# A change to a kernel

A Trainium2 kernel in Tile. Each change is traced through the code before it is run; then its result is given, and at the end why.

## The inputs

From the reference program:

~~~python
D_MODEL = 1024
BATCH = 1
SEQ = 1024
DEPTH = 2
PLE_DIM = 256
N_EVEN = (DEPTH + 1) // 2
N_ODD = DEPTH // 2
SSD_HEADS = 16
SSD_HEAD_DIM = 64
SSD_INNER = SSD_HEADS * SSD_HEAD_DIM
SSD_GROUPS = 2
SSD_HPG = SSD_HEADS // SSD_GROUPS
SSD_STATE = 128
SSD_CONV = 4
SSD_CHUNK = 128
SSD_XBC = SSD_INNER + 2 * SSD_GROUPS * SSD_STATE
SC_DIM = 1024
SC_CONV = 3
MIX_IN = SSD_INNER + SSD_XBC + SSD_HEADS + 3 * SC_DIM
MIX_OUT = SSD_INNER + SC_DIM
ATTN_HEADS = 16
ATTN_KV_HEADS = 4
ATTN_GROUP = ATTN_HEADS // ATTN_KV_HEADS
ATTN_HEAD_DIM = 64
WINDOW = 128
ATTN_BLOCK = 128
QKV_DIM = (ATTN_HEADS + 2 * ATTN_KV_HEADS) * ATTN_HEAD_DIM
D_FF = ((8 * D_MODEL + 3 * 256 - 1) // (3 * 256)) * 256
ALPHA = (2 * DEPTH) ** 0.25
BETA = (8 * DEPTH) ** -0.25
LN_EPS = 1e-5
RMS_EPS = 1e-5
kernel_name = 'hybrid_ssd_shortconv_swa_deepnorm'
~~~

The reference program's inputs, by name, type and shape:

~~~text
x: float32 [1, 1024, 1024]
p: float32 [2, 1, 1024, 256]
w_in_mix: float32 [1, 1024, 5648]
ssd_conv_w: float32 [1, 4, 1536]
ssd_conv_b: float32 [1, 1536]
ssd_dt_bias: float32 [1, 16]
ssd_a_log: float32 [1, 16]
ssd_d: float32 [1, 16]
ssd_norm_w: float32 [1, 1024]
sc_conv_w: float32 [1, 3, 1024]
w_out_mix: float32 [1, 2048, 1024]
w_qkv: float32 [1, 1024, 1536]
b_qkv: float32 [1, 1536]
attn_sinks: float32 [1, 16]
w_o: float32 [1, 1024, 1024]
b_o: float32 [1, 1024]
ln_mix_g: float32 [2, 1024]
ln_mix_b: float32 [2, 1024]
w_ffn_gate: float32 [2, 1024, 2816]
w_ffn_up: float32 [2, 1024, 2816]
w_ffn_down: float32 [2, 2816, 1024]
ln_ffn_g: float32 [2, 1024]
ln_ffn_b: float32 [2, 1024]
w_ple: float32 [2, 256, 1024]
w_ple_gate: float32 [2, 1024, 1024]
b_ple_gate: float32 [2, 1024]
~~~

## The kernel

This version passes the check below. Parts that the changes do not touch are left out, as marked.

~~~python
from contextlib import ExitStack
import concourse.bass as bass
import concourse.tile as tile
from concourse import mybir
from concourse._compat import with_exitstack
F32 = mybir.dt.float32
F32R = mybir.dt.float32r
AF = mybir.ActivationFunctionType
ALU = mybir.AluOpType
AX = mybir.AxisListType
PSUM = bass.MemoryType.PSUM
P = 128
NT = 1024
HB = 512
KT = 8
MT = 8
LAG = 4
PLAG = 6
NFF = 22
NCH = 8
ALPHA = 4.0 ** 0.25
EPS = 1e-5
NEG = -1.0e30
_VEC = [("conv_w", 48), ("conv_b", 12), ("ssd_d", 8), ("norm_w", 8), ("sc_w", 24), ("b_q", 8), ("b_k", 2), ("b_o", 8),
        ("ln_mix_g", 16), ("ln_mix_b", 16), ("ln_ffn_g", 16), ("ln_ffn_b", 16), ("b_ple", 16)]
VC = {}
# ... lines 27 to 30 left out
NVEC = _n
RC = {"dt_bias": 0, "a_log": 16, "sinks": 32, "b_v": 48}
NROW = 48 + 256
@with_exitstack
def trunk(ctx: ExitStack, tc: tile.TileContext, xT, pT, w_in, w_dt, w_out, w_q, w_k, w_v, w_o, w_gate, w_up, w_down,
          w_pg, w_p, vecs, rows, consts, sel, out, dbg=None):
    nc = tc.nc
    V = nc.vector
    G = nc.gpsimd
    A = nc.scalar
    T = nc.tensor
    cpool = ctx.enter_context(tc.tile_pool(name="cpool", bufs=1))
    xpool = ctx.enter_context(tc.tile_pool(name="xpool", bufs=16))
    wpool = ctx.enter_context(tc.tile_pool(name="wpool", bufs=3))
    spool = ctx.enter_context(tc.tile_pool(name="spool", bufs=2))
    room = {}
    def open_rooms(*names):
        for n in names:
            c = ExitStack()
            kw = {"space": PSUM} if n.startswith("ps") else {"side": "right"}
            room[n] = c, c.enter_context(tc.tile_pool(name="room_" + n, bufs=8 if n == "r" else 1, reuse_waits="tile", **kw))
    def close_rooms(*names):
        for n in names:
            room.pop(n)[0].close()
    def pool(stack, name, bufs=1, side=None):
        return stack.enter_context(tc.tile_pool(name=name, bufs=bufs, side=side, reuse_waits="tile"))
    def bank(tag, name):
        if "ps8" in room:
            return room["ps8"][1].tile([P, HB], F32, tag="ps", name=name, bufs=8)
        return room["ps"][1].tile([P, HB], F32, tag=tag, name=name, bufs={"g": 2, "c": 1, "a": 3, "b": 2}[tag])
    gtags, gcount = ["g", "g", "c"], [0]
    cst = cpool.tile([P, 640], F32, name="cst")
    ident, tri, mask, ones = cst[:, 0:128], cst[:, 128:256], cst[:, 256:512], cst[:, 512:640]
    vec = cpool.tile([P, NVEC], F32, name="vec")
    row = cpool.tile([P, NROW], F32, name="row")
    mean = cpool.tile([P, P], F32, name="mean")
    mean_r = cpool.tile([P, P], F32R, name="mean_r")
    eps = cpool.tile([P, 1], F32, name="eps")
    V.memset(eps, EPS)
    cen = row[:, 0:32]
    def vcol(name, i):
        c = VC[name] + i
        return vec[:, c:c + 1]
    def hs(H):
        return slice(H * HB, (H + 1) * HB)
    def f4(pool, name, tag="f"):
        return (pool or room["r"][1]).tile([P, NT], F32, tag=tag, name=name)
    open_rooms("r", "ps")
    def x4(name, pool=None, tag="x"):
        return (pool or xpool).tile([P, 2, HB], F32R, tag=tag, name=name)
    def gps(name="g"):
        gcount[0] += 1
        return bank(gtags[gcount[0] % len(gtags)], name)
    def split(X, src, lo_eng=None):
        A.copy(X[:, 0, :], src)
        (lo_eng or V).tensor_sub(X[:, 1, :], src, X[:, 0, :].bitcast(F32))
    count = [0]
    wpools = [wpool]
    lo_eng = [V, G]
    def unit(ap, parts=1, at=None):
        k = count[0]
        count[0] += 1
        with tc.high_priority() if k >= 5 else ExitStack():
            st = spool.tile([P, KT, P], F32, tag="st", name="st")
            if at is None:
                wpools.append(wpools.pop(0))
            W = (at or wpools[-1]).tile([P, 2, KT, P], F32R, tag="w", name="W")
            for i in range(parts):
                ks = slice(i * KT // parts, (i + 1) * KT // parts)
                nc.sync.dma_start(st[:, ks], ap[:, ks])
                A.copy(W[:, 0, ks], st[:, ks])
                lo_eng[k % len(lo_eng)].tensor_sub(W[:, 1, ks], st[:, ks], W[:, 0, ks].bitcast(F32))
        return W
    def mm3(ps, W, i, X, first, last):
        T.matmul(ps, W[:, 0, i, :], X[:, 0, :], start=first, stop=False)
        T.matmul(ps, W[:, 0, i, :], X[:, 1, :], start=False, stop=False)
        T.matmul(ps, W[:, 1, i, :], X[:, 0, :], start=False, stop=last)
    def col(W, X, H, ps=None):
        ps = ps or gps()
        for i in range(KT):
            mm3(ps, W, i, X[i][H], i == 0, i == KT - 1)
        return ps
    def stt(out, in0, scalar, in1, op0, op1, eng=None):
        return (eng or V).scalar_tensor_tensor(out=out, in0=in0, scalar=scalar, in1=in1, op0=op0, op1=op1)
    def lag_order(n, lag):
        seq = []
        for i in range(n + lag):
            if i < n:
                seq.append((i, 0))
            if i >= lag:
                seq.append((i - lag, 1))
        return seq
    def dump(name, aps):
        if dbg is not None and name in dbg:
            for i, a in enumerate(aps):
                nc.sync.dma_start(dbg[name][i], a)
    class Norm:
        def __init__(self, pool, r, dst, g, b, base, X, new=None, centered=False):
            self.new, self.centered = new, centered
            self.pool, self.r, self.dst, self.g, self.b, self.base, self.X = pool, r, dst, g, b, base, X
            self.s, self.piv, self.q = {}, {}, {}
        def square(self, H, m):
            rm = self.r[m][:, hs(H)]
            if m == 0:
                self.q[H] = self.pool.tile([P, HB], F32, tag="lnq", name="lnq", bufs=2)
                A.activation(self.q[H], rm, AF.Square)
            else:
                sq = self.pool.tile([P, HB], F32, tag="lnt", name="lnt", bufs=2)
                A.activation(sq, rm, AF.Square)
                V.tensor_add(self.q[H], self.q[H], sq)
        def add(self, H, m):
            r, h = self.r, hs(H)
            if self.centered:
                return self.square(H, m)
            if m == 0:
                self.s[H] = self.pool.tile([P, HB], F32, tag="lns", name="lns", bufs=2)
            elif m == 1:
                V.tensor_add(self.s[H], r[0][:, h], r[1][:, h])
            elif m <= 3:
                V.tensor_add(self.s[H], self.s[H], r[m][:, h])
            if m == 3:
                sr = self.pool.tile([P, HB], F32R, tag="lnt", name="lnr", bufs=2)
                A.copy(sr, self.s[H])
                pp = bank("b", "lnp")
                T.matmul(pp, mean_r, sr, start=True, stop=True)
                self.piv[H] = pp
                stt(self.s[H], pp, -4.0, self.s[H], ALU.mult, ALU.add)
                for j in range(4):
                    V.tensor_sub(r[j][:, h], r[j][:, h], pp)
                    self.square(H, j)
            elif m > 3:
                V.tensor_sub(r[m][:, h], r[m][:, h], self.piv[H])
                self.square(H, m)
                V.tensor_add(self.s[H], self.s[H], r[m][:, h])
        def finish(self, H):
            r, h, X, dst = self.r, hs(H), self.X, self.dst
            rs = bank("a", "lnw")
            if self.centered:
                T.matmul(rs, mean, self.q[H], start=True, stop=True)
                sd = self.q[H]
                A.activation(sd, rs, AF.Sqrt, bias=eps)
                V.reciprocal(out=rs, in_=sd)
                return self.scale(H, rs)
            dl = bank("a", "lnd")
            T.matmul(dl, mean, self.s[H], start=True, stop=True)
            T.matmul(rs, mean, self.q[H], start=True, stop=True)
            d2 = self.pool.tile([P, HB], F32, tag="lnt", name="lnt", bufs=2)
            A.activation(d2, dl, AF.Square)
            sd = self.q[H]
            V.tensor_tensor(out=sd, in0=rs, in1=d2, op=ALU.subtract)
            A.activation(sd, sd, AF.Sqrt, bias=eps)
            for j in range(KT):
                V.tensor_sub(r[j][:, h], r[j][:, h], dl)
                if j == 3:
                    V.reciprocal(out=rs, in_=sd)
            self.scale(H, rs)
        def scale(self, H, rs):
            r, h, X, dst = self.r, hs(H), self.X, self.dst
            for j in range(KT):
                if dst[j] is None:
                    dst[j] = f4(None, f"r{j}")
                stt(r[j][:, h], r[j][:, h], vcol(self.g, self.base + j), rs, ALU.mult, ALU.mult)
                A.activation(dst[j][:, h], r[j][:, h], AF.Identity, bias=vcol(self.b, self.base + j))
                X[j][H] = self.new(j, H) if self.new else x4(f"x{j}{H}")
                split(X[j][H], dst[j][:, h], G if j % 2 == 0 else V)
    B11, B21, B22, T1, T3, T4, T2 = range(7)
    NPAIR = NFF // 2 - 1
    def ffn_half(w, H, X, sg, hC, means=None):
        wg, wu, f = w
        if means is None:
            pg = col(wg, X, H)
        else:
            pg, pm = gps(), bank("b", "xm")
            for i in range(KT):
                mm3(pg, wg, i, X[i][H], i == 0, i == KT - 1)
                for l in range(2):
                    T.matmul(pm, mean_r, X[i][H][:, l, :], start=i == l == 0, stop=i == KT - 1 and l == 1)
            xm, xmd = means
            A.activation(xm, pm, AF.Copy, scale=0.5)
            nc.gpsimd.dma_start(xmd[H], xm)
        with tc.high_priority():
            A.activation(sg, pg, AF.Silu)
        pu = col(wu, X, H)
        with tc.high_priority():
            V.tensor_tensor(out=sg, in0=sg, in1=pu, op=ALU.mult)
            nc.sync.dma_start(hC[H, f], sg)
    def ffn_first(layer, X, tp, norm, extra):
        hC = tc.dram_tile([2, 2, P, HB], F32, name=f"hC{layer}")
        xmd = tc.dram_tile([2, P, HB], F32, name=f"xm{layer}")
        wpools[:] = [wpool]
        w = [(unit(w_gate[layer, 0]), unit(w_up[layer, 0]), 0),
             (unit(w_gate[layer, 1]), unit(w_up[layer, 1], at=extra[0]), 1)]
        for i in range(2):
            ffn_half(w[i], 0, X, tp.tile([P, HB], F32, tag="sg", name="sg"), hC,
                     (tp.tile([P, HB], F32, tag="sg", name="xm"), xmd) if i == 0 else None)
            if i == 0:
                norm.finish(1)
        return w, hC, xmd, extra
    def ffn(layer, first, X, r, X2):
        w01, hC, xmd, (wq, cq) = first
        hT = tc.dram_tile([7, NPAIR, P, HB], F32, name=f"hT{layer}")
        xs = tc.dram_tile([KT, P, NT], F32, name=f"xs{layer}")
        c1 = ExitStack()
        f1 = pool(c1, "f1")
        ta = pool(c1, "ta", bufs=3)
        tb = pool(c1, "tb", bufs=4)
        def two(pl, name, tag="T"):
            return pl.tile([P, 2, 2, HB], F32R, tag=tag, name=name)
        def f2(name):
            return f1.tile([P, HB], F32, tag="s1", name=name, bufs=3)
        for w in w01:
            ffn_half(w, 1, X, f2("sg"), hC, (f2("xm"), xmd) if w is w01[0] else None)
        def centres(f):
            t = wq.tile([P, 2, KT, P], F32, tag="w", name="dc")
            nc.gpsimd.dma_start(t, w_down[layer, f:f + 2].rearrange("f p k c -> p f k c"))
            yield
            for i in range(2):
                A.activation(t[:, i], t[:, i], AF.Identity, scale=-1.0 / 1024.0, accum_out=cen[:, f + i:f + i + 1])
            if f:
                V.tensor_add(cen[:, NFF + f // 2 - 1:NFF + f // 2], cen[:, f:f + 1], cen[:, f + 1:f + 2])
        Ta, Tb = [], []
        for k in range(4):
            a, b = r[k], r[4 + k]
            nc.sync.dma_start(xs[k], a)
            nc.sync.dma_start(xs[4 + k], b)
        for k in range(4):
            a, b = r[k], r[4 + k]
            h0, h1 = slice(0, HB), slice(HB, NT)
            V.tensor_sub(a[:, h0], a[:, h1], a[:, h0])
            V.tensor_sub(a[:, h1], b[:, h1], a[:, h1])
            V.tensor_sub(b[:, h1], b[:, h1], a[:, h0])
            V.tensor_sub(b[:, h0], b[:, h0], b[:, h1])
            for src, pl, to, eng in ((b, tb, Tb, V), (a, ta, Ta, G)):
                if pl is ta and k == 3:
                    t = [x4(f"T{k}{i}") for i in range(2)]
                    for i in range(2):
                        split(t[i], src[:, hs(i)], eng)
                    to.append(t)
                    continue
                t = two(pl, f"T{k}")
                sv = src.rearrange("p (b n) -> p b n", b=2)
                A.copy(t[:, :, 0, :], sv)
                eng.tensor_sub(t[:, :, 1, :], sv, t[:, :, 0, :].bitcast(F32))
                to.append((t[:, 0], t[:, 1]))
        Bv = {B11: [X[k][0] for k in range(4)], B21: [X[4 + k][0] for k in range(4)], B22: [X[4 + k][1] for k in range(4)],
              T1: [t[0] for t in Ta], T3: [t[1] for t in Ta], T4: [t[0] for t in Tb], T2: [t[1] for t in Tb]}
        def cast_sub(W, src, eng=None):
            A.copy(W[:, 0], src)
            (eng or V).tensor_sub(W[:, 1], src, W[:, 0].bitcast(F32))
        def weights(ap0, ap1):
            with tc.high_priority():
                a = spool.tile([P, KT, P], F32, tag="st", name="st")
                nc.sync.dma_start(a, ap0)
                b = spool.tile([P, KT, P], F32, tag="st", name="st")
                nc.sync.dma_start(b, ap1)
                def w8(name):
                    return wpool.tile([P, 2, KT, P], F32R, tag="w", name=name)
                lo, hi = slice(0, 4), slice(4, 8)
                wA = w8("wA")
                cast_sub(wA, a)
                s1 = f2("s1").rearrange("p (k m) -> p k m", m=P)
                V.tensor_add(s1, b[:, lo], b[:, hi])
                V.tensor_sub(b[:, lo], a[:, lo], b[:, lo])
                V.tensor_sub(a[:, lo], s1, a[:, lo])
                V.tensor_sub(a[:, hi], a[:, hi], a[:, lo])
                wS = w8("wS")
                cast_sub(wS, a)
                wU = x4("wU", f1, "hc").rearrange("p l (k m) -> p l k m", m=P)
                cast_sub(wU, s1)
                wV = w8("wV")
                cast_sub(wV, b)
            return {B11: (wA, 0), B21: (wA, 4), T2: (wS, 0), B22: (wS, 4), T1: (wU, 0), T3: (wV, 0), T4: (wV, 4)}
        def prod(ps, Ws, which, first):
            W, o = Ws[which]
            for k in range(4):
                x = Bv[which][k]
                for j, (l, xl) in enumerate(((0, 0), (0, 1), (1, 0))):
                    T.matmul(ps, W[:, l, o + k, :], x[:, xl, :], start=first and k == 0 and j == 0, stop=k == 3 and j == 2,
                             skip_group_check=True)
        def seven(Ws, kind):
            c1_, c2_ = f4(None, "c1"), f4(None, "c2")
            h0, h1 = slice(0, HB), slice(HB, NT)
            def hp(f, *a, **k):
                with tc.high_priority():
                    f(*a, **k)
            x, y, z = bank("a", "px"), bank("a", "py"), bank("a", "pz")
            prod(x, Ws, B11, True)
            hp(A.copy, c1_[:, h0], x)
            prod(y, Ws, B21, True)
            hp(V.tensor_add, c1_[:, h0], c1_[:, h0], y)
            prod(x, Ws, T2, False)
            hp(A.copy, c1_[:, h1], x)
            prod(z, Ws, T1, True)
            hp(A.copy, c2_[:, h1], z)
            prod(x, Ws, T3, False)
            hp(V.tensor_add, c2_[:, h1], c2_[:, h1], x)
            if kind == "swap":
                prod(x, Ws, T4, False)
                prod(z, Ws, B22, False)
            else:
                prod(z, Ws, B22, False)
            hp(V.tensor_add, c1_[:, h1], c1_[:, h1], z)
            if kind != "swap":
                prod(x, Ws, T4, False)
            return c1_, c2_, x
        def load_t(src):
            t = f4(xpool, "tf", "x").rearrange("p (b n) -> p b n", b=2)
            nc.gpsimd.dma_start(t, src.rearrange("b p n -> p b n"))
            return t
        cs = centres(0)
        for q in range(NPAIR):
            f = 2 * q + 2
            h0, h1 = slice(0, HB), slice(HB, NT)
            cs = centres(f) if q else cs
            next(cs)
            g1, g2, px = seven(weights(w_gate[layer, f], w_gate[layer, f + 1]), "")
            with tc.high_priority():
                A.activation(g1, g1, AF.Silu)
                A.activation(g2[:, h1], g2[:, h1], AF.Silu)
                A.activation(g2[:, h0], px, AF.Silu)
            next(cs, None)
            if q == 0:
                cs = centres(f)
                next(cs)
            u1, u2, px = seven(weights(w_up[layer, f], w_up[layer, f + 1]), "")
            if q == NPAIR - 1:
                early = [[load_t(hT[w, i:i + 2]) for i in (0, 2)] for w in (B11, B21)]
            with tc.high_priority():
                V.tensor_tensor(out=u2[:, h0], in0=g2[:, h0], in1=px, op=ALU.mult)
            next(cs, None)
            V.tensor_tensor(out=u2[:, h1], in0=u2[:, h1], in1=g2[:, h1], op=ALU.mult)
            V.tensor_tensor(out=u1, in0=u1, in1=g1, op=ALU.mult)
            def keep(t, at, n=2):
                nc.sync.dma_start(hT[at:at + n, q].rearrange("b p n -> p b n"), t.rearrange("p (b n) -> p b n", n=HB))
            keep(u2, B21)
            keep(u1[:, h0], B11, 1)
            n1, n2 = f4(xpool, "n1", "x"), f4(xpool, "n2", "x")
            V.tensor_sub(n1[:, h0], u1[:, h1], u1[:, h0])
            V.tensor_sub(n1[:, h1], u2[:, h1], u1[:, h1])
            V.tensor_sub(n2[:, h1], u2[:, h1], n1[:, h0])
            V.tensor_sub(n2[:, h0], u2[:, h0], n2[:, h1])
            keep(n1, T1)
            keep(n2, T4)
        c1.close()
        cq.close()
        close_rooms("r")
        c2 = ExitStack()
        fe = pool(c2, "fe")
        wraw = pool(c2, "wraw", bufs=4)
        ft = pool(c2, "ft")
        lnp = pool(c2, "lnp", side="right")
        chunks = [(0, 4), (4, 4), (8, 2)]
        rr = [f4(ft if m == KT - 1 else xpool, f"rr{m}", "rl" if m == KT - 1 else "x") for m in range(KT)]
        def residuals(ms, rx, xm):
            for m in ms:
                t = rx.pop(0)
                V.tensor_sub(t, t, xm)
                stt(rr[m], t, ALPHA, rr[m], ALU.mult, ALU.add)
        turn = [0]
        def t8(name):
            i = turn[0] % 6
            turn[0] += 1
            return (fe if i < 2 else ft).tile([P, 2, 2, HB], F32R, tag="t", name=name, bufs=2 if i < 2 else 4)
        def split_t(st):
            t = t8("tt")
            with tc.high_priority():
                A.copy(t[:, :, 0], st)
                V.tensor_sub(t[:, :, 1], st, t[:, :, 0].bitcast(F32))
            return t
        x8 = {}
        def new(j, H):
            if j % 2 == 0:
                x8[H] = wraw.tile([P, 2, 2, HB], F32R, tag="wr", name=f"x{j}{H}") if H == 1 and j >= 4 else t8(f"x{j}{H}")
            return x8[H][:, j % 2]
        norm = Norm(lnp, rr, rr, "ln_ffn_g", "ln_ffn_b", 8 * layer, X2, new, True)
        touched = set()
        def add(m, H, ps):
            o = rr[m][:, hs(H)]
            with tc.high_priority():
                if (m, H) in touched:
                    V.tensor_tensor(out=o, in0=o, in1=ps, op=ALU.add)
                else:
                    A.copy(o, ps)
            touched.add((m, H))
        for ch, (q0, n) in enumerate(chunks):
            kps = range(n // 2)
            def w8(src, name, kp, which):
                W = wpool.tile([P, 2, KT, P], F32R, tag="w", name=name)
                w = W.rearrange("p l (k m) c -> p l k m c", k=2)
                if len(src.shape) == 3:
                    src = src.rearrange("p (k m) c -> p k m c", k=2)
                if which in (T3, B22):
                    A.copy(w[:, 0], src)
                    V.tensor_sub(w[:, 1], src, w[:, 0].bitcast(F32))
                    return W
                for i in range(2):
                    f = 2 * (q0 + 2 * kp + i) + 2
                    c = NFF + f // 2 - 1 if which == T1 else f if which == B11 else f + 1
                    c = cen[:, c:c + 1]
                    A.activation(w[:, 0, i], src[:, i], AF.Identity, bias=c)
                    stt(w[:, 1, i], src[:, i], c, w[:, 0, i].bitcast(F32), ALU.add, ALU.subtract)
                return W
            def direct(kp, j):
                with tc.high_priority():
                    st = spool.tile([P, KT, P], F32, tag="st", name="st")
                    for i in range(2):
                        src = w_down[layer, 2 * (q0 + 2 * kp + i) + 2 + j].rearrange("p (m e) c -> p m e c", e=2)[:, :, 0, :]
                        nc.sync.dma_start(st[:, 4 * i:4 * i + 4], src)
                    return w8(st, "wd", kp, (B11, B21)[j])
            raws, s1s = [], []
            def raw_load():
                with tc.high_priority() if ch else ExitStack():
                    v = {}
                    for j in (0, 1) if ch else (1, 0):
                        for kp in kps:
                            t = wraw.tile([P, 2, KT, P], F32, tag="wr", name="wr")
                            for i in range(2):
                                (nc.sync if ch else nc.gpsimd).dma_start(t[:, i], w_down[layer, 2 * (q0 + 2 * kp + i) + 2 + j])
                            v[kp, j] = t.rearrange("p k (m e) c -> p k m e c", e=2)
                    raws.extend([(v[kp, 0], v[kp, 1]) for kp in kps])
            def left(kp, which):
                a, b = raws[kp]
                a11, a21, a12, a22 = a[:, :, :, 0, :], a[:, :, :, 1, :], b[:, :, :, 0, :], b[:, :, :, 1, :]
                if which == T2:
                    s1s.append(xpool.tile([P, 2, 4, P], F32, tag="x", name="s1"))
                    V.tensor_add(s1s[kp], a21, a22)
                    V.tensor_sub(a21, a11, a21)
                    V.tensor_sub(a11, s1s[kp], a11)
                    return a11
                if which == B22:
                    V.tensor_sub(a12, a12, a11)
                return {T1: s1s[kp], T3: a21, B22: a12, T4: a22}[which]
            xb, yb = [bank("a", f"dx{p}") for p in range(4)], None
            raw_load()
            rx = []
            for step, which in enumerate((B11, B21, T2, T1, T3, B22, T4)):
                into_x = step % 2 == 0
                if step in (1, 3):
                    yb = [bank("a", f"dy{p}") for p in range(4)]
                bs = xb if into_x else yb
                fresh = step in (0, 1, 3)
                for kp in kps:
                    if step == 0 or step == 1 and ch:
                        W = direct(kp, step)
                    elif step == 1:
                        with tc.high_priority():
                            W = w8(raws[kp][step][:, :, :, 0, :], "wd", kp, which)
                    else:
                        with tc.high_priority():
                            W = w8(left(kp, which), "wd", kp, which)
                    q = q0 + 2 * kp
                    tt = split_t(early[step][kp] if ch == 0 and step < 2 else load_t(hT[which, q:q + 2]))
                    for i in range(2):
                        kk = 2 * kp + i
                        t = tt[:, i]
                        for p in range(4):
                            for j, (l, xl) in enumerate(((0, 0), (0, 1), (1, 0))):
                                T.matmul(bs[p], W[:, l, 4 * i + p, :], t[:, xl, :], start=fresh and kk == 0 and j == 0,
                                         stop=kk == n - 1 and j == 2, skip_group_check=True)
                if ch == 1:
                    residuals([[], [0], [1], [2], [3], [4, 5], [6, 7]][step], rx, xm)
                    for m in [[0], [1], [2], [3], [4, 5], [6, 7], []][step]:
                        rx.append(f4(xpool, "rx", "x"))
                        nc.gpsimd.dma_start(rx[-1], xs[m])
                elif ch == 0 and step == 6:
                    xm = f4(xpool, "xm", "x")
                    nc.gpsimd.dma_start(xm.rearrange("p (h n) -> p h n", h=2), xmd.rearrange("h p n -> p h n"))
                for p in range(4):
                    for m, H in {B11: [(0, 0)], B21: [(0, 0)], T2: [(0, 1)], T1: [(1, 1)], T3: [(1, 1)], B22: [(0, 1)], T4: [(1, 0)]}[which]:
                        add(2 * p + m, H, bs[p])
        loaded = ple_load(layer, wraw, t8)
        hh = [split_t(load_t(hC[H])) for H in range(2)]
        lo_eng[:] = [V]
        Wd = []
        for i in range(2):
            with tc.high_priority():
                st = spool.tile([P, KT, P], F32, tag="st", name="st")
                nc.sync.dma_start(st, w_down[layer, i])
                W = wpool.tile([P, 2, KT, P], F32R, tag="w", name="W")
                c = cen[:, i:i + 1]
                A.activation(W[:, 0], st, AF.Identity, bias=c)
                stt(W[:, 1], st, c, W[:, 0].bitcast(F32), ALU.add, ALU.subtract)
            Wd.append(W)
        for H in range(2):
            for m in range(MT):
                ps = bank("a", "dn")
                for i in range(2):
                    mm3(ps, Wd[i], m, hh[H][:, i], i == 0, i == 1)
                add(m, H, ps)
                with tc.high_priority() if H == 0 else ExitStack():
                    norm.add(H, m)
            if H == 0:
# ... lines 523 to 527 left out
    class As:
        def __init__(self, pool, tag):
            self.pool, self.tag = pool, tag
        def tile(self, shape, dtype, tag, name):
            return self.pool.tile(shape, dtype, tag=self.tag, name=name)
    pws = tc.dram_tile([2, KT, 2, P, HB], F32, name="pws")
    def ple_load(layer, wraw, t8):
        PX = []
        for kt in range(2):
            st = spool.tile([P, KT, P], F32, tag="st", name="st")
            nc.sync.dma_start(st, pT[layer, kt])
            sv = st.rearrange("p (h a) b -> p h (a b)", h=2)
            t = wraw.tile([P, 2, 2, HB], F32R, tag="wr", name=f"p{kt}")
            A.copy(t[:, :, 0], sv)
            G.tensor_sub(t[:, :, 1], sv, t[:, :, 0].bitcast(F32))
            PX.append((t[:, 0], t[:, 1]))
        Wp = []
        for i in range(2):
            st = spool.tile([P, KT, P], F32, tag="st", name="st")
            nc.sync.dma_start(st, w_p[layer, i])
            t = t8(f"wp{i}").rearrange("p a b n -> p a (b n)").rearrange("p a (k m) -> p a k m", m=P)
            A.copy(t[:, 0], st)
            G.tensor_sub(t[:, 1], st, t[:, 0].bitcast(F32))
            Wp.append((t[:, 0], t[:, 1]))
        return PX, Wp
    def ple_products(layer, PX, Wp, ms):
        for m in ms:
            t = f4(xpool, "pwt", "x")
            for H in range(2):
                pw = bank("a", "pw")
                hi, lo = Wp[m // 4]
                for i in range(2):
# ... lines 560 to 562 left out
                    T.matmul(pw, lo[:, k, :], PX[i][H][:, 0, :], start=False, stop=i == 1)
                A.copy(t[:, hs(H)], pw)
            nc.gpsimd.dma_start(pws[layer, m].rearrange("h p n -> p h n"), t.rearrange("p (h n) -> p h n", h=2))
    def ple(layer, r, X, tp, norm, newX, spill):
        W = {}
        def pieces(m):
            with tc.high_priority():
                st = spool.tile([P, KT, P], F32, tag="st", name="st")
                nc.sync.dma_start(st, w_pg[layer, m])
                hi, lo = [xpool.tile([P, KT, P], F32R, tag="x", name=n) for n in ("wh", "wl")]
                A.copy(hi, st)
                V.tensor_sub(lo, st, hi.bitcast(F32))
            return hi, lo
        for m in range(4):
            W[m] = pieces(m)
        for m, H in lag_order(MT, PLAG):
# ... lines 579 to 583 left out
            pw = tp.tile([P, HB], F32, tag="pw", name="pwt", bufs=2)
            nc.gpsimd.dma_start(pw, pws[layer, m, H])
            ps = bank("a", "pg")
            sg = tp.tile([P, HB], F32, tag="ft", name="sgm", bufs=2)
# ... lines 588 to 615 left out
    def residual(ra, m, pl, src):
        ra[m] = f4(pl, f"ra{m}")
        nc.sync.dma_start(ra[m], src)
    def out_proj(Ws, X, r, norm, lag, scale=1.0, then=None):
        W = {}
        for m, H in lag_order(MT, lag):
# ... lines 622 to 642 left out
    def empty():
        return [[None, None] for _ in range(KT)]
    X = empty()
    xf = [f4(None, f"xf{j}") for j in range(KT)]
    early = []
    for H in range(2):
# ... lines 649 to 656 left out
    YS = [None] * 8
    ysc = [None] * 8
    with ExitStack() as mctx:
        tcm = pool(mctx, "tcm")
        def t2(name):
            return tcm.tile([P, HB], F32, tag="t2", name=name, bufs=3)
# ... lines 663 to 667 left out
        cwh = ts.tile([P, 60], F32, name="cwh")
        V.tensor_scalar_mul(out=cwh, in0=vec[:, VC["conv_w"]:VC["conv_w"] + 60], scalar1=0.5)
        SEL = ts.tile([P, 8, P], F32R, name="SEL")
        A2 = ts.tile([P, NT], F32R, name="A2")
        V.memset(A2[:48].bitcast(F32), 0.0)
        def steps():
# ... lines 674 to 677 left out
            wst = ts.tile([P, KT, 16], F32, name="wst")
            nc.sync.dma_start(wst, w_dt)
            Wdt = ts.tile([P, KT, 32], F32R, name="Wdt")
# ... lines 681 to 685 left out
            dtT = [ts.tile([32, HB], F32, name="dtT", tag="h", bufs=3) for _ in range(2)]
# ... lines 687 to 695 left out
            def sm(name):
                return ts.tile([P, P], F32, name=name)
            def smt(name):
                return ts.tile([P, P], F32, tag="smt", name=name, bufs=4)
            def c16(ap):
                return ap.rearrange("p (c h) -> p c h", h=16)
            def b16(ap):
                return ap.unsqueeze(1).broadcast_to([P, 8, 16])
# ... lines 704 to 723 left out
            ea = ts.tile([P, 16], F32, name="ea")
# ... lines 725 to 744 left out
        BC = {}
# ... lines 746 to 761 left out
        def ssd(g):
# ... lines 763 to 765 left out
            for Q in range(4):
                xdt = ts.tile([P, 2, HB], F32, tag="xdt", name="xdt")
                cbm = ts.tile([P, 2, P], F32, tag="cbm", name="cbm", bufs=2)
                hin = [None, None]
                for ci in range(2):
# ... lines 771 to 777 left out
                    def hb(t):
                        return t[:, c * 16 + 8 * g:c * 16 + 8 * g + 8].unsqueeze(2).broadcast_to([P, 8, 64])
# ... lines 780 to 783 left out
                    if c < NCH - 1:
                        xw = ts.tile([P, HB], F32, tag="xw", name="xw")
                        V.tensor_tensor(out=xw.rearrange("p (h d) -> p h d", d=64), in0=v, in1=hb(dx), op=ALU.mult)
                        bp2 = bank("b", "bt")
                        T.transpose(bp2[:, 0:P], Bt_[:, cs], ident)
                        Btok = ts.tile([P, P], F32, tag="btok", name="btok", bufs=2)
                        A.copy(Btok, bp2[:, 0:P])
                        sp = bank("b", "st")
                        T.matmul(sp, Btok, xw, start=True, stop=True)
                        hn = ts.tile([P, HB], F32, tag="h", name="h", bufs=3)
                        if hprev is None:
                            A.copy(hn, sp)
                        else:
                            V.tensor_tensor(out=hn.rearrange("p (h d) -> p h d", d=64),
# ... lines 798 to 801 left out
                for p in range(4):
                    j = 4 * g + p
                    gp = bank("a", "seg")
                    for k in range(2):
                        hd = 8 * g + 2 * p + k
                        T.matmul(gp[:, k * 256:(k + 1) * 256], SEL[:48, j, 64 * k:64 * k + 1].broadcast_to([48, P]), A2[:48, qs],
                                 start=True, stop=True)
                    M = ts.tile([P, HB], F32, tag="m", name="m", bufs=3)
                    for k in range(2):
# ... lines 811 to 816 left out
                    V.tensor_tensor(out=M.rearrange("p (k q) -> p k q", k=2), in0=M.rearrange("p (k q) -> p k q", k=2),
                                    in1=cbm.rearrange("p c l -> p (c l)").unsqueeze(1).broadcast_to([P, 2, 256]), op=ALU.mult)
                    yd = bank("a", "yd")
                    for k in range(2):
                        for ci in range(2):
                            T.matmul(yd[64 * k:64 * k + 64, ci * P:(ci + 1) * P], xdt[:, ci, p * P + 64 * k:p * P + 64 * k + 64],
                                     M[:, k * 256 + ci * P:k * 256 + (ci + 1) * P], start=True, stop=True)
                    yo = bank("a", "yo")
                    lo = P if Q == 0 else 0
                    for ci in range(2):
                        if hin[ci] is not None:
                            T.matmul(yo[:, ci * P:(ci + 1) * P], hin[ci][:, p * P:(p + 1) * P],
                                     Ct_[:, (2 * Q + ci) * P:(2 * Q + ci + 1) * P], start=True, stop=True)
                    T.matmul(yo[:, 256:512], SEL[:48, j, :], A2[:48, qs], start=True, stop=True)
                    e2 = ts.tile([P, 256], F32, tag="e2", name="e2", bufs=2)
                    A.activation(e2, yo[:, 256:512], AF.Exp)
# ... lines 833 to 836 left out
        def group(g):
            if g == 0:
                YS[0:2] = xbc_tiles((0, 1), early)
            for j in range(2 if g == 0 else 0, 4):
                if j == 3 and g == 0:
                    BC["dt"] = steps()
                YS[4 * g + j] = xbc_tiles((4 * g + j,))[0]
            BC[g] = (xbc_tiles((8 + g,))[0], xbc_tiles((10 + g,))[0])
        group(0)
        lo_eng[:] = [G]
        ssd(0)
        group(1)
        ssd(1)
        for j in range(8):
            if j == 2:
                sctx.close()
                ysp = pool(mctx, "ysp", bufs=6)
            Wc, Wh, Wb = unit(w_in[28 + j]), unit(w_in[36 + j]), unit(w_in[20 + j])
            pre = f4(prep, "spre")
            o = f4(bcp[0] if j < 2 else ysp, f"ysc{j}")
            ysc[j] = o
            for H in range(2):
                pc = col(Wc, X, H)
                t = t2("c")
                A.copy(t, pc)
                ph = col(Wh, X, H)
                V.tensor_tensor(out=pre[:, hs(H)], in0=t, in1=ph, op=ALU.mult)
                acc = o[:, hs(H)]
                A.activation(acc, pre[:, hs(H)], AF.Copy, scale=vcol("sc_w", j * 3 + 2))
                for s in (1, 2):
                    lo, hi = max(H * HB, s), (H + 1) * HB
                    stt(o[:, lo:hi], pre[:, lo - s:hi - s], vcol("sc_w", j * 3 + 2 - s), o[:, lo:hi], ALU.mult, ALU.add)
                pb = col(Wb, X, H)
                V.tensor_tensor(out=acc, in0=acc, in1=pb, op=ALU.mult)
        dump("ysc", ysc)
        lo_eng[:] = [V, G]
        prectx.close()
        rctx = ExitStack()
        rp = pool(rctx, "racc0", bufs=8, side="right")
        ra = [None] * 8
        XY = empty()
        XS = empty()
        def split_sc(j):
            for H in range(2):
                XS[j][H] = x4(f"sc{j}{H}")
                split(XS[j][H], ysc[j][:, hs(H)])
        def rms(g, q):
            for H in range(2):
                vp = bank("b", "rms")
                T.matmul(vp, ones, q[H], start=True, stop=True)
                A.activation(q[H], vp, AF.Sqrt, bias=eps, scale=1.0 / 512.0)
                V.reciprocal(out=q[H], in_=q[H])
                for jj in range(4):
                    m = 4 * g + jj
                    y = YS[m][:, hs(H)]
                    stt(y, y, vcol("norm_w", m), q[H], ALU.mult, ALU.mult)
        for g in range(2):
            q = [tcm.tile([P, HB], F32, tag="rq", name="rq", bufs=2) for _ in range(2)]
            for jj in range(4):
                m = 4 * g + jj
                W = unit(w_in[m])
                residual(ra, m, rp, xT[m].rearrange("p a b -> p (a b)"))
                zps = [col(W, X, H) for H in range(2)]
                if m == 7:
                    for j in range(8):
                        split_sc(j)
                for H in range(2):
                    th = t2("zt")
                    A.activation(th, zps[H], AF.Tanh, scale=0.5)
                    stt(th, th, 1.0, zps[H], ALU.add, ALU.mult)
                    y = YS[m][:, hs(H)]
                    stt(y, th, 0.5, y, ALU.mult, ALU.mult)
                    if jj == 0:
# ... lines 910 to 917 left out
    def phase(name, rctx):
        c, cq = ExitStack(), ExitStack()
        wq = pool(cq, name + "q")
        w2 = pool(c, name + "w", bufs=2)
        Tp = pool(c, name + "t")
        wpools[:] = [wpool] * 3 + [wq] + [w2] * 2
        def leave():
            rctx.close()
            c.close()
            wpools[:] = [wpool]
        return Tp, leave, (wq, cq)
    Tp, leave, extra = phase("f0", rctx)
    for j in range(8):
        for H in range(2):
            XY[j][H] = x4(f"y{j}{H}")
            split(XY[j][H], YS[j][:, hs(H)], G if j % 3 == 2 else V)
    r = [None] * 8
    X = empty()
# ... lines 936 to 941 left out
    X = ffn_ple(0, first, X, r, xmid, True)
    def attend(m, t, jj, q, kh, kl, vt, o, ta):
        s = ta.tile([P, 2, 2, 256], F32, tag="s", name="s", bufs=3)
        sm = ta.tile([P, 3, 2, 2], F32, tag="sm", name="sm", bufs=4)
# ... lines 946 to 964 left out
        V.tensor_tensor(out=es, in0=sk, in1=nm, op=ALU.subtract)
        V.tensor_scalar_mul(out=nm, in0=nm, scalar1=-1.0)
# ... lines 967 to 971 left out
        V.tensor_tensor(out=den, in0=den, in1=es, op=ALU.add)
        V.reciprocal(out=den, in_=den)
# ... lines 974 to 976 left out
        pt = [ta.tile([P, 4, P], F32, tag="pt", name="pt", bufs=3) for _ in range(2)]
# ... lines 978 to 993 left out
    with ExitStack() as actx:
# ... lines 995 to 999 left out
        for t in range(2):
            W = unit(w_k[t])
            kh = [ta.tile([P, NT], F32R, name=f"kh{t}{i}") for i in range(2)]
            kl = [ta.tile([P, NT], F32R, name=f"kl{t}{i}") for i in range(2)]
# ... lines 1004 to 1014 left out
        vt = ta.tile([P, 8, 256], F32, name="vt")
# ... lines 1016 to 1026 left out
        O = []
        lo_eng[:] = [G]
        for m in range(MT):
            t = m // 4
            W = unit(w_q[m])
            o = f4(None, f"o{m}")
            O.append(o)
            for H in range(2):
                ps = col(W, X, H)
                q = ta.tile([P, 2, HB], F32R, tag="q", name="q", bufs=2)
# ... lines 1037 to 1044 left out
        XO = empty()
# ... lines 1046 to 1055 left out
    X = empty()
    def reload(m):
        residual(ra, m, rp, xmid[m])
        with tc.high_priority():
            A.activation(ra[m], ra[m], AF.Identity, scale=ALPHA, bias=vcol("b_o", m))
# ... lines 1061 to 1069 left out
    def cols(w):
        k, m = w.shape
        return np.ascontiguousarray(w.reshape(k // P, P, m // P, P).transpose(2, 1, 0, 3))
    def rws(w):
        k, m = w.shape
        return np.ascontiguousarray(w.reshape(k // P, P, m // P, P))
    def fcols(v):
        return v.reshape(-1, P).T
# ... lines 1078 to 1125 left out
_ARGS = ["xT", "pT", "w_in", "w_dt", "w_out", "w_q", "w_k", "w_v", "w_o", "w_gate", "w_up", "w_down", "w_pg", "w_p",
         "vecs", "rows", "consts", "sel"]
def build(d, dbg_names=()):
    import concourse.bacc as _bacc
    nc = _bacc.Bacc("TRN2", target_bir_lowering=False, num_devices=1)
    arrays, args = {}, []
    for name in _ARGS:
        arrays[f"in_{name}"] = d[name]
        args.append(nc.dram_tensor(f"in_{name}", d[name].shape, F32, kind="ExternalInput").ap())
    args.append(nc.dram_tensor("out_0_dram", (KT, P, NT), F32, kind="ExternalOutput").ap())
    dbg = {n: nc.dram_tensor("dbg_" + n, (KT, P, NT), F32, kind="ExternalOutput").ap() for n in dbg_names}
    with tile.TileContext(nc) as tc:
        trunk(tc, *args, dbg=dbg)
    return nc, arrays
def kernel(**inputs):
    import numpy as np
    from concourse.bass_utils import run_bass_kernel_spmd as _run
    nc, arrays = build(_layout(inputs))
    res = _run(nc, [arrays], core_ids=[0])
    o = res.results[0]["out_0_dram"]
    return np.ascontiguousarray(np.asarray(o).reshape(1024, NT).T).reshape(1, NT, 1024)
~~~

## The check

Each version is built for the chip and then run in the instruction-level simulator with its race detector on. The run must end, and the outputs must be finite and agree with the reference within bounds. A version can fail by a data race, a semaphore race, a deadlock, NaN or inf, wrong values, a read of memory that it has not written, or a refusal by the build. The simulator fills memory that was never written with NaN and refuses most reads of bytes that still belong to an earlier tile. Tile gives a tile its slot at its first write; tiles of one tag take their slots in the order in which the code first writes them, while other ready work may be reordered; a deadlock over slots is found when the kernel is built.

## Change 1, to the kernel above

~~~diff
--- before.py
+++ after.py
@@ -67,7 +67,7 @@
     mean_r = cpool.tile([P, P], F32R, name="mean_r")
     eps = cpool.tile([P, 1], F32, name="eps")
     V.memset(eps, EPS)
-    cen = row[:, 0:32]
+    cen = vec[:, 0:64].rearrange("p (l n) -> p l n", l=2)
     def vcol(name, i):
         c = VC[name] + i
         return vec[:, c:c + 1]
@@ -195,19 +195,9 @@
                 split(X[j][H], dst[j][:, h], G if j % 2 == 0 else V)
     B11, B21, B22, T1, T3, T4, T2 = range(7)
     NPAIR = NFF // 2 - 1
-    def ffn_half(w, H, X, sg, hC, means=None):
+    def ffn_half(w, H, X, sg, hC):
         wg, wu, f = w
-        if means is None:
-            pg = col(wg, X, H)
-        else:
-            pg, pm = gps(), bank("b", "xm")
-            for i in range(KT):
-                mm3(pg, wg, i, X[i][H], i == 0, i == KT - 1)
-                for l in range(2):
-                    T.matmul(pm, mean_r, X[i][H][:, l, :], start=i == l == 0, stop=i == KT - 1 and l == 1)
-            xm, xmd = means
-            A.activation(xm, pm, AF.Copy, scale=0.5)
-            nc.gpsimd.dma_start(xmd[H], xm)
+        pg = col(wg, X, H)
         with tc.high_priority():
             A.activation(sg, pg, AF.Silu)
         pu = col(wu, X, H)
@@ -221,8 +211,7 @@
         w = [(unit(w_gate[layer, 0]), unit(w_up[layer, 0]), 0),
              (unit(w_gate[layer, 1]), unit(w_up[layer, 1], at=extra[0]), 1)]
         for i in range(2):
-            ffn_half(w[i], 0, X, tp.tile([P, HB], F32, tag="sg", name="sg"), hC,
-                     (tp.tile([P, HB], F32, tag="sg", name="xm"), xmd) if i == 0 else None)
+            ffn_half(w[i], 0, X, tp.tile([P, HB], F32, tag="sg", name="sg"), hC)
             if i == 0:
                 norm.finish(1)
         return w, hC, xmd, extra
@@ -239,15 +228,7 @@
         def f2(name):
             return f1.tile([P, HB], F32, tag="s1", name=name, bufs=3)
         for w in w01:
-            ffn_half(w, 1, X, f2("sg"), hC, (f2("xm"), xmd) if w is w01[0] else None)
-        def centres(f):
-            t = wq.tile([P, 2, KT, P], F32, tag="w", name="dc")
-            nc.gpsimd.dma_start(t, w_down[layer, f:f + 2].rearrange("f p k c -> p f k c"))
-            yield
-            for i in range(2):
-                A.activation(t[:, i], t[:, i], AF.Identity, scale=-1.0 / 1024.0, accum_out=cen[:, f + i:f + i + 1])
-            if f:
-                V.tensor_add(cen[:, NFF + f // 2 - 1:NFF + f // 2], cen[:, f:f + 1], cen[:, f + 1:f + 2])
+            ffn_half(w, 1, X, f2("sg"), hC)
         Ta, Tb = [], []
         for k in range(4):
             a, b = r[k], r[4 + k]
@@ -337,33 +318,39 @@
             t = f4(xpool, "tf", "x").rearrange("p (b n) -> p b n", b=2)
             nc.gpsimd.dma_start(t, src.rearrange("b p n -> p b n"))
             return t
-        cs = centres(0)
+        xsum = wq.tile([P, 2, NT], F32, tag="w", name="xsum")
+        def token_sum(q):
+            acc, new = xsum[:, 0], xsum[:, 1]
+            if 1 < q <= KT:
+                G.tensor_add(acc, acc, new)
+            if q < KT:
+                nc.gpsimd.dma_start(new if q else acc, xs[q])
+            elif q == KT:
+                for H in range(2):
+                    pm = bank("a", "xm")
+                    T.matmul(pm, mean, acc[:, hs(H)], start=True, stop=True)
+                    A.copy(new[:, hs(H)], pm)
+                nc.gpsimd.dma_start(xmd.rearrange("h p n -> p h n"), new.rearrange("p (h n) -> p h n", h=2))
         for q in range(NPAIR):
             f = 2 * q + 2
             h0, h1 = slice(0, HB), slice(HB, NT)
-            cs = centres(f) if q else cs
-            next(cs)
             g1, g2, px = seven(weights(w_gate[layer, f], w_gate[layer, f + 1]), "")
             with tc.high_priority():
                 A.activation(g1, g1, AF.Silu)
                 A.activation(g2[:, h1], g2[:, h1], AF.Silu)
                 A.activation(g2[:, h0], px, AF.Silu)
-            next(cs, None)
-            if q == 0:
-                cs = centres(f)
-                next(cs)
             u1, u2, px = seven(weights(w_up[layer, f], w_up[layer, f + 1]), "")
             if q == NPAIR - 1:
                 early = [[load_t(hT[w, i:i + 2]) for i in (0, 2)] for w in (B11, B21)]
             with tc.high_priority():
                 V.tensor_tensor(out=u2[:, h0], in0=g2[:, h0], in1=px, op=ALU.mult)
-            next(cs, None)
             V.tensor_tensor(out=u2[:, h1], in0=u2[:, h1], in1=g2[:, h1], op=ALU.mult)
             V.tensor_tensor(out=u1, in0=u1, in1=g1, op=ALU.mult)
             def keep(t, at, n=2):
                 nc.sync.dma_start(hT[at:at + n, q].rearrange("b p n -> p b n"), t.rearrange("p (b n) -> p b n", n=HB))
             keep(u2, B21)
             keep(u1[:, h0], B11, 1)
+            token_sum(q)
             n1, n2 = f4(xpool, "n1", "x"), f4(xpool, "n2", "x")
             V.tensor_sub(n1[:, h0], u1[:, h1], u1[:, h0])
             V.tensor_sub(n1[:, h1], u2[:, h1], u1[:, h1])
@@ -426,7 +413,7 @@
                 for i in range(2):
                     f = 2 * (q0 + 2 * kp + i) + 2
                     c = NFF + f // 2 - 1 if which == T1 else f if which == B11 else f + 1
-                    c = cen[:, c:c + 1]
+                    c = cen[:, layer, c:c + 1]
                     A.activation(w[:, 0, i], src[:, i], AF.Identity, bias=c)
                     stt(w[:, 1, i], src[:, i], c, w[:, 0, i].bitcast(F32), ALU.add, ALU.subtract)
                 return W
@@ -507,7 +494,7 @@
                 st = spool.tile([P, KT, P], F32, tag="st", name="st")
                 nc.sync.dma_start(st, w_down[layer, i])
                 W = wpool.tile([P, 2, KT, P], F32R, tag="w", name="W")
-                c = cen[:, i:i + 1]
+                c = cen[:, layer, i:i + 1]
                 A.activation(W[:, 0], st, AF.Identity, bias=c)
                 stt(W[:, 1], st, c, W[:, 0].bitcast(F32), ALU.add, ALU.subtract)
             Wd.append(W)
@@ -847,6 +834,24 @@
         ssd(0)
         group(1)
         ssd(1)
+        cctx = ExitStack()
+        def centres():
+            cp = pool(cctx, "cen", bufs=3, side="right")
+            units = [(l, f) for l in range(2) for f in range(NFF)]
+            ts_ = {}
+            for i in range(len(units) + 2):
+                if i < len(units):
+                    l, f = units[i]
+                    ts_[i] = cp.tile([P, KT, P], F32, tag="c", name="dc")
+                    nc.gpsimd.dma_start(ts_[i], w_down[l, f])
+                if i >= 2:
+                    l, f = units[i - 2]
+                    t = ts_.pop(i - 2)
+                    A.activation(t, t, AF.Identity, scale=-1.0 / 1024.0, accum_out=cen[:, l, f:f + 1])
+                    if f % 2 and f > 1:
+                        V.tensor_add(cen[:, l, NFF + f // 2 - 1:NFF + f // 2], cen[:, l, f - 1:f], cen[:, l, f:f + 1])
+                    yield
+        cs = centres()
         for j in range(8):
             if j == 2:
                 sctx.close()
@@ -868,8 +873,11 @@
                     stt(o[:, lo:hi], pre[:, lo - s:hi - s], vcol("sc_w", j * 3 + 2 - s), o[:, lo:hi], ALU.mult, ALU.add)
                 pb = col(Wb, X, H)
                 V.tensor_tensor(out=acc, in0=acc, in1=pb, op=ALU.mult)
+                for _ in range(4) if j >= 2 else ():
+                    next(cs, None)
         dump("ysc", ysc)
         lo_eng[:] = [V, G]
+        cctx.close()
         prectx.close()
         rctx = ExitStack()
         rp = pool(rctx, "racc0", bufs=8, side="right")
~~~

### Trace

1. Hunks in order:
- `cen` moves from `row[:, 0:32]` to `vec[:, 0:64]`, viewed as [P, 2, 32].
- `ffn_half` loses `means`, its PSUM bank `xm`, its extra matmuls and the DMA to `xmd`. Both callers lose the `xm` tiles (tags `sg` and `s1`).
- `ffn` loses `centres(f)` and its `next` calls. It gains `xsum` in `wq`, tag `w`, and `token_sum(q)`.
- `w8` and the final `Wd` code index `cen[:, layer, ...]`.
- The mixer gains a generator `centres()` with a right-side pool `cen` (3 bufs), driven from the short-conv loop and closed by `cctx.close()`.

2. Which `vec` columns does `cen` now overwrite? Accumulating `_VEC` gives conv_w 0-47, conv_b 48-59, ssd_d 60-67, norm_w 68-75, sc_w 76-99. The code that fills `VC` is left out, but `vec[:, VC["conv_w"]:VC["conv_w"] + 60]` agrees with conv_w and conv_b adjoining. Layer 0 writes columns 0-31 and layer 1 writes 32-63. The largest inner index is `NFF + f // 2 - 1` at f=21, which is 22+10-1 = 31, so the last column is 63. That covers conv_w, conv_b and four ssd_d columns. It does not touch norm_w or sc_w, which are read during and after the new writes.

3. Does anything read columns 0-63 after the first centre is written? The first `next(cs, None)` runs at j=2, H=0, after `ssd(0)`, `group(1)` and `ssd(1)` have been issued. Convolution coefficients belong to `xbc_tiles`, whose last printed call is in `group(1)`, and to the copy `cwh`. The bodies of `ssd` and `xbc_tiles` are partly left out, but the calls precede the writes in program order. Tile records the write-after-read on `vec`, so reordering cannot move an accumulator write ahead of a pending read. Lines 910-917 are not shown. The printed reads after this point are sc_w, norm_w, b_o and the norm parameters, all above column 63. Layer 1 is attention and no printed line there reads conv or ssd_d. The old home `row[:, 0:32]` simply keeps dt_bias and a_log.

4. Are all 44 centres produced? `units` has 2*22 = 44 entries and the range has 46 trips. Trips 0 and 1 only load. Trip 2 loads unit 2, reduces unit 0 and yields. Trip 23 loads (1,1) and reduces (0,21), adding columns 20 and 21 into 31. Trip 45 loads nothing and reduces (1,21). There are 44 yields. The driver calls `next` 6 values of j * 2 * 4 = 48 times, so the generator ends before `cctx.close()`, the surplus calls returning the default.

5. Are the values the same as before? The old code summed `t[:, i]` for f+i, scaled by -1/1024. The new one sums `w_down[l, f]`, the same [P, KT, P] block, with the same scale. The old pair sum was formed at even f in column `NFF + f//2 - 1`; now at odd f, as f=3 gives 22+1-1 = 22, matching the old f=2. The pair (0,1) is skipped both ways, by `if f:` before and by `f > 1` now. In `w8`, f is even: T1 at f=2 reads 22, B11 reads 2, B21 reads 3. At q0=8, i=1 f is 20 and T1 reads 31. Every column used is written, for both layers. Does `accum_out` start from the old contents of `vec`? The old target held dt_bias/a_log before layer 0 and layer 0's own centres before layer 1. Accumulating onto them would have spoiled the centres already, whereas the activation-table page describes the output as sums of results along the free dimension.

6. Can the three `c` slots lock? At trip i the live tiles are i, i-1 and i-2. Tile i takes the slot of i-3, whose activation was issued at trip i-1. The GpSimd DMA of tile i waits on ScalarE work earlier in the code, and that work waits only on its own load and on accesses to `vec` earlier in the code. The cycle does not form. GpSimd also performs weight subtractions here (`lo_eng[:] = [G]`), and those use no `c` tile.

7. Space: three tiles of 8*128*4 = 4096 bytes make 12 KiB on the right. The pool opens after `sctx.close()` and closes before `prectx.close()`, hence last opened, first closed. `ysp` is created first, at the start of j=2. After both closes, `racc0` takes 32 KiB on the right. The sizes of the `sctx` and `prep` pools are in left-out lines, so no total can be formed.

8. Name clash: `cs` becomes a local of `trunk`, and `ssd` slices `Bt_[:, cs]`. The line that binds it there is left out, but `ssd` is called only before the new assignment, and the unchanged code needed its own binding.

9. Does `token_sum` add eight tiles exactly once? q=0 loads xs[0] into `acc`. q=1 loads xs[1] into `new`, with no add. q=2 adds xs[1] and then loads xs[2]. q=5 adds xs[4] and loads xs[5]. q=7 adds xs[6] and loads xs[7]. q=8 adds xs[7] and takes the `elif`. q=9 does nothing. NPAIR is 10, so q=8 happens. `xs` received `r` before the in-place T transforms, by `nc.sync.dma_start(xs[k], a)`; Tile orders both the DRAM read and the transforms after it.

10. Is the scaling the same? In `Norm`, `mean_r` times four tiles' sum gives the pivot subtracted as -4.0*pp, so `mean_r` holds 1/512; the old 0.5 made it 1/1024. `mean` is applied to sums over eight tiles for the mean square in `finish`, so it holds 1/1024. The result is the same mean of x, now in fp32 rather than from split parts.

11. Operand legality: `G.tensor_add(acc, acc, new)` is SBUF only, so the GpSimd ban on PSUM in the Trainium skill's PSUM page does not bite. The matmul pairs F32 `mean` with an F32 slice [P,512], one 2 KiB bank. `A.copy` drains PSUM to SBUF, and the DMA leaves from SBUF with matching [P,2,512] views.

12. Slots: `xsum` is 2*1024*4 = 8 KiB, equal to the W tile sharing tag `w` in one-buffer `wq`. That W is last read in `ffn_half(w, 1, ...)` for `w01[1]`, before `token_sum(0)` first writes `xsum`. The last reader of `new` is the xmd DMA at q=8, before `cq.close()`. Are banks available? By q=8 both `seven` calls have issued and `px` is consumed by the `u2[:, h0]` multiply. Each `pm` takes a rotating slot and is drained by its copy. Nothing held across the call needs a result of it.

13. Reader of `xmd`: the load at ch=0, step 6 comes after the q=8 write in program order, and both halves are filled. The removed producer leaves no reader unfed.

14. Weighing: no fault was found. The riskiest access is the centre writes over `vec[:, 0:64]`, closed by starting the generator only at `if j >= 2`, after `ssd(1)`, with Tile tracking the earlier reads. What remains open is a hidden late read of ssd_d and the unseen right-side space. The forecast is that the version passes.

Verdict before the run: it passes the check (chance of passing: 86 in 100).

### Result

The version passed the check. It also gave the right result on a Trainium2 chip.

## Why change 1 passed

A near version produced NaN or inf:

~~~text
NonfiniteError: xm0_5467 has 131072 nan elements, 100%
~~~

From that version to this one (the hunks that bear on the fault; 7 others are left out):

~~~diff
--- before.py
+++ after.py
@@ -196,17 +196,7 @@
     B11, B21, B22, T1, T3, T4, T2 = range(7)
     NPAIR = NFF // 2 - 1
-    def ffn_half(w, H, X, sg, hC, means=None):
+    def ffn_half(w, H, X, sg, hC):
         wg, wu, f = w
-        if True:
-            pg = col(wg, X, H)
-        else:
-            pg, pm = gps(), bank("b", "xm")
-            for i in range(KT):
-                mm3(pg, wg, i, X[i][H], i == 0, i == KT - 1)
-                for l in range(2):
-                    T.matmul(pm, mean_r, X[i][H][:, l, :], start=i == l == 0, stop=i == KT - 1 and l == 1)
-            xm, xmd = means
-            A.activation(xm, pm, AF.Copy, scale=0.5)
-            nc.gpsimd.dma_start(xmd[H], xm)
+        pg = col(wg, X, H)
         with tc.high_priority():
             A.activation(sg, pg, AF.Silu)
@@ -222,6 +212,5 @@
              (unit(w_gate[layer, 1]), unit(w_up[layer, 1], at=extra[0]), 1)]
         for i in range(2):
-            ffn_half(w[i], 0, X, tp.tile([P, HB], F32, tag="sg", name="sg"), hC,
-                     (tp.tile([P, HB], F32, tag="sg", name="xm"), xmd) if i == 0 else None)
+            ffn_half(w[i], 0, X, tp.tile([P, HB], F32, tag="sg", name="sg"), hC)
             if i == 0:
                 norm.finish(1)
@@ -240,13 +229,5 @@
             return f1.tile([P, HB], F32, tag="s1", name=name, bufs=3)
         for w in w01:
-            ffn_half(w, 1, X, f2("sg"), hC, (f2("xm"), xmd) if w is w01[0] else None)
-        def centres(f):
-            t = wq.tile([P, 2, KT, P], F32, tag="w", name="dc")
-            nc.gpsimd.dma_start(t, w_down[layer, f:f + 2].rearrange("f p k c -> p f k c"))
-            yield
-            for i in range(2):
-                A.activation(t[:, i], t[:, i], AF.Identity, scale=-1.0 / 1024.0, accum_out=cen[:, f + i:f + i + 1])
-            if f:
-                V.tensor_add(cen[:, NFF + f // 2 - 1:NFF + f // 2], cen[:, f:f + 1], cen[:, f + 1:f + 2])
+            ffn_half(w, 1, X, f2("sg"), hC)
         Ta, Tb = [], []
         for k in range(4):
@@ -338,10 +319,20 @@
             nc.gpsimd.dma_start(t, src.rearrange("b p n -> p b n"))
             return t
-        cs = centres(0)
+        xsum = wq.tile([P, 2, NT], F32, tag="w", name="xsum")
+        def token_sum(q):
+            acc, new = xsum[:, 0], xsum[:, 1]
+            if 1 < q <= KT:
+                G.tensor_add(acc, acc, new)
+            if q < KT:
+                nc.gpsimd.dma_start(new if q else acc, xs[q])
+            elif q == KT:
+                for H in range(2):
+                    pm = bank("a", "xm")
+                    T.matmul(pm, mean, acc[:, hs(H)], start=True, stop=True)
+                    A.copy(new[:, hs(H)], pm)
+                nc.gpsimd.dma_start(xmd.rearrange("h p n -> p h n"), new.rearrange("p (h n) -> p h n", h=2))
         for q in range(NPAIR):
             f = 2 * q + 2
             h0, h1 = slice(0, HB), slice(HB, NT)
-            cs = centres(f) if q else cs
-            next(cs)
             g1, g2, px = seven(weights(w_gate[layer, f], w_gate[layer, f + 1]), "")
             with tc.high_priority():
@@ -365,4 +351,5 @@
             keep(u2, B21)
             keep(u1[:, h0], B11, 1)
+            token_sum(q)
             n1, n2 = f4(xpool, "n1", "x"), f4(xpool, "n2", "x")
             V.tensor_sub(n1[:, h0], u1[:, h1], u1[:, h0])
~~~

The easiest place to break was `xmd`. Both old writers, `nc.gpsimd.dma_start(xmd[H], xm)` for H 0 and 1, are gone. Yet `ffn` still loads all of `xmd` at `ch == 0 and step == 6`, and `residuals` subtracts it.

`token_sum` keeps it right. At q = 8, below NPAIR = 10, it adds the eighth `xs` tile, multiplies by `mean`, copies both halves into `new` and stores them with `nc.gpsimd.dma_start(xmd.rearrange("h p n -> p h n"), ...)`. That stands before the load in program order, and Tile orders the pair.

The near version had `if True:` in `ffn_half`, so the branch that filled `xmd` was dead, and it had no `token_sum`. Its message names `xm0_5467` with 131072 NaN elements. That is 2 * 128 * 512, the whole of `tc.dram_tile([2, P, HB], F32, name=f"xm{layer}")` for layer 0. The rule is the task's own: memory never written holds NaN.

The moved centres hold too. They cover columns 0 to 63 of `vec`, whose printed readers are issued before `if j >= 2` starts the generator. All 44 units are reduced within 48 calls.

The trace in hindsight. Steps 9 and 13 decided it: step 9 counts eight tiles added once with q = 8 reached, and step 13 finds that the removed producer "leaves no reader unfed", which is the near version's fault.

Step 10 rested on inference: `-4.0` alone does not fix `mean_r` at 1/512, and the lines that fill both matrices are left out; the old `scale=0.5` makes the values likely. Steps 3, 7 and 8 leaned on hidden lines of `ssd`, `xbc_tiles` and the pools. The pass settles the open doubts on a late `ssd_d` read, on right-side space and on the name `cs`; the chip run agrees.

To carry over. When a change removes the writer of a DRAM scratch tile whose reader stays, find the new writer, check that the loop reaches the trip that stores it, and check that the store covers the whole tile before the load.
